# A change to a kernel

A Trainium2 kernel in raw Bass. Each change is traced through the code before it is run; then its result is given, and at the end why.

## The inputs

From the reference program:

~~~python
D_MODEL = 1024
BATCH = 1
SEQ = 256
DEPTH = 2
N_MIXERS = 2
N_EVEN = (DEPTH + 1) // 2
N_ODD = DEPTH // 2
NORM_EPS = 1e-6
RWKV_HEAD_DIM = 64
RWKV_HEADS = D_MODEL // RWKV_HEAD_DIM
LORA_DECAY = 64
LORA_AAA = 64
LORA_MV = 32
LORA_GATE = 160
LNX_EPS = 64e-5
N_SHIFT_MIX = 6
S5_GROUP = 16
S5_GROUPS = D_MODEL // S5_GROUP
S5_STATE = 64
S5_DT_MIN = 1e-3
S5_DT_MAX = 1e-1
S5_EIG_MAX = -1e-4
D_FF = 2816
N_EXPERTS = 8
TOP_K = 2
D_EXPERT = 3584
MOE_BLOCK = 256
kernel_name = 'rwkv7_s5_moe_hybrid'
~~~

The reference program's inputs, by name, type and shape:

~~~text
x: float32 [1, 256, 1024]
norm_mix: float32 [2, 1024]
norm_ffn: float32 [2, 1024]
final_norm: float32 [1024]
rwkv_mu: float32 [1, 6, 1024]
rwkv_w_rkv: float32 [1, 3, 1024, 1024]
rwkv_w0: float32 [1, 1024]
rwkv_w1: float32 [1, 1024, 64]
rwkv_w2: float32 [1, 64, 1024]
rwkv_a0: float32 [1, 1024]
rwkv_a1: float32 [1, 1024, 64]
rwkv_a2: float32 [1, 64, 1024]
rwkv_g1: float32 [1, 1024, 160]
rwkv_g2: float32 [1, 160, 1024]
rwkv_k_k: float32 [1, 1024]
rwkv_k_a: float32 [1, 1024]
rwkv_r_k: float32 [1, 16, 64]
rwkv_lnx_w: float32 [1, 1024]
rwkv_lnx_b: float32 [1, 1024]
rwkv_w_o: float32 [1, 1024, 1024]
rwkv_v0: float32 [0, 1024]
rwkv_v1: float32 [0, 1024, 32]
rwkv_v2: float32 [0, 32, 1024]
s5_lam_re: float32 [1, 64, 64]
s5_lam_im: float32 [1, 64, 64]
s5_log_step: float32 [1, 64]
s5_b_re: float32 [1, 64, 64, 16]
s5_b_im: float32 [1, 64, 64, 16]
s5_c_re: float32 [1, 64, 16, 64]
s5_c_im: float32 [1, 64, 16, 64]
s5_d: float32 [1, 1024]
s5_w_glu: float32 [1, 1024, 2048]
s5_b_glu: float32 [1, 2048]
ffn_gate: float32 [1, 1024, 2816]
ffn_up: float32 [1, 1024, 2816]
ffn_down: float32 [1, 2816, 1024]
moe_router: float32 [1, 1024, 8]
moe_gate: float32 [1, 8, 1024, 3584]
moe_up: float32 [1, 8, 1024, 3584]
moe_down: float32 [1, 8, 3584, 1024]
~~~

## The kernel

This version passes the check below. Parts that the changes do not touch are left out, as marked.

~~~python
from contextlib import ExitStack
import math
import numpy as np
import concourse.bass as bass
from concourse import mybir
F32 = mybir.dt.float32
I32 = mybir.dt.int32
U32 = mybir.dt.uint32
ALU = mybir.AluOpType
ACT = mybir.ActivationFunctionType
F32R = mybir.dt.float32r
AX_X = mybir.AxisListType.X
P = 128
D = 1024
T = 256
KC = D // P
HEADS, HD = 16, 64
FF, FE, NEXP = 2816, 3584, 8
STATES = 64
CH = 64
# ... lines 21 to 26 left out
NGLU = 8
NRING = 4
# ... lines 29 to 32 left out
NQ = 4
# ... lines 34 to 40 stand in the diff
          "k_k", "k_a", "r_k", "ln_w", "ln_b", "s5_d", "glu_a", "glu_b"]
C_ID, C_ONE, C_HEAD, C_M2, C_EYE, C_LVL = 0, 128, 256, 384, 512, 576
C_CUM = C_LVL + LEVELS * CH
C_IOTA = C_CUM + 128
C_TOK = C_IOTA + 128
C_E8 = C_TOK + 256
C_RST = C_E8 + 8
C_HSEL = C_RST + 512
C_SPR = C_HSEL + 64
C_END = C_SPR + 256
# ... lines 51 to 73 left out
def build(nc, xT, prm_d, con_d, wsq, wffn, wglu, wmoe, lora1_d, lora2_d, s5p_d, s5b_d, s5c_d, rout_d, out_d):
    with ExitStack() as ctx:
        base = 16512
        usable = 229368
        def at(name, shape, dt, off_kb=None, off=None):
            o = base + (int(off_kb * 1024) if off is None else off)
            n = int(np.prod(shape[1:])) * 4
            assert o + n <= usable, (name, o, n)
            return nc.alloc_sbuf_tensor_at(name, shape, dt, offset=o)
        names = {}
        def S(name):
            if name not in names:
                names[name] = ctx.enter_context(nc.semaphore(name))
            return names[name]
        RING = at("RING", [P, NRING, NARROW], F32, 0)
        RLO = at("RLO", [P, NRING, NARROW], F32R, 0)
        RHI = at("RHI", [P, 2, NARROW], F32R, 32)
# ... lines 91 to 96 left out
        CON = at("CON", [P, C_END], F32, 80)
# ... lines 98 to 133 left out
        AR = at("AR", [P, KC, 2, 2, 2, CH], F32, r(64))
        WC = at("WC", [P, KC, 4], F32, off=r(116) * 1024)
# ... lines 136 to 155 left out
        WOH = [at(f"WOH{n}", [P, NARROW], F32R, o) for n, o in enumerate((48, r(104)))]
# ... lines 157 to 163 left out
        BK = [CW[:, STEP], CW[:, 0], BK2[:, :, :, :]]
# ... lines 165 to 186 left out
        S5P = at("S5P", [P, 3, 32], F32, r(112))
# ... lines 188 to 218 stand in the diff
        head_ones = CON[:, C_HEAD:C_HEAD + P]
        def prm(name, j=None):
            o = PARAMS.index(name) * KC
            if j is None:
                return PRM[:, o:o + KC].unsqueeze(2).to_broadcast([P, KC, T])
# ... lines 224 to 226 left out
        def flat(ap):
            return ap.rearrange("p a b -> p (a b)")
        def item(n):
            return RING[:, n % NRING, :], S(f"f_in{n % NRING}"), 16 * (n // NRING + 1)
        def glu_in(t):
            if t < NRING:
# ... lines 233 to 246 stand in the diff
        RG_AT = (None, 0, 2, 1)
        G_BANK = (5, 6, 7, 3)
        W_BANK = (6, 0, 1, 2)
        SUM_BANK = (7, 7, 3, 0, 4)
        SPREAD_BANK = {0: 3, 1: 3, 2: 4, 4: 0}
# ... lines 252 to 255 left out
        def spread_scale(n, chunks):
            first = SPREAD_BANK[n]
            return PS[:, first:first + 4, 0:QT].unsqueeze(1).to_broadcast([P, chunks, 4, QT])
        halves = (slice(0, KC // 2), slice(KC // 2, KC))
        block = ctx.enter_context(nc.Block())
        def chain(eng, name):
            count = [0]
            def link(ins):
                count[0] += 1
                ins.then_inc(S(name), 1)
                eng.wait_ge(S(name), count[0])
            return link
        @block.sync
        def _(sp):
# ... lines 270 to 281 left out
            for n in range(NRING, NSQ):
                sp.wait_ge(S("used"), n - NRING + 1)
                load(n, wsq[ORDER[n]])
            for t in range(NFFN):
                if t < 2:
                    sp.wait_ge(S("used"), 13 + t)
                else:
                    sp.wait_ge(S("f_alo"), 2 * (t - 1))
                sp.dma_start(FRA[:, t % 2, :], wffn[t][:, 0:NARROW]).then_inc(S(f"fa_in{t % 2}"), 16)
                if t < 2:
                    sp.wait_ge(S("used"), 15)
                else:
                    sp.wait_ge(S("f_blo"), t - 1)
                sp.dma_start(FRB[:, t % 2, :], wffn[t][:, NARROW:WIDE]).then_inc(S(f"fb_in{t % 2}"), 16)
            sp.wait_ge(S("used"), NSQ + NFFN)
            for t in range(NGLU):
# ... lines 298 to 327 stand in the diff
                pair = slice(2 * g, 2 * g + 2)
                sp.wait_ge(S("n_out"), 24 + 2 * (g + 1))
                sp.dma_start(out_d[:, pair, :], HN[:, pair, :]).then_inc(S("out_sent"), 16)
            sp.wait_ge(S("out_sent"), 16 * NG)
        @block.scalar
        def _(act):
            def square(n, sq, chunks):
                act.activation(flat(sq[:, chunks, :]), flat(HT[:, chunks, :]), ACT.Square).then_inc(S("sq"), 1)
# ... lines 336 to 341 stand in the diff
                act.wait_ge(S(f"x_in{n}"), 16)
                square(0, XX, h)
            act.wait_ge(S("const_in"), 16)
            for j in range(KC):
                if j == KC // 2:
                    root(0)
                act.activation(HNP[:, j, 1:T + 1], HT[:, j, :], ACT.Copy, scale=prm("mix0", j)).then_inc(S("x_gain"), 1)
# ... lines 349 to 358 left out
            def weight_high(n):
# ... lines 360 to 364 left out
                for h in range(2):
                    cols = slice(h * D, (h + 1) * D)
# ... lines 367 to 545 left out
            for t in range(NFFN):
# ... lines 547 to 552 left out
                act.activation(FHH[:, t % 2, :], FHF[:, t % 2, :], ACT.Copy).then_inc(S("f_hh"), 1)
# ... lines 554 to 564 left out
            root(2)
# ... lines 566 to 588 stand in the diff
            act.wait_ge(S("t_rstd"), 1)
            for b in range(2):
                act.wait_ge(S("xt_ps"), b + 1)
                act.activation(XTOK[:, b, :], flat(PS[:, 1 + 3 * b:3 + 3 * b, :]), ACT.Copy, scale=RT[:, b, 13, 0:1])\
# ... lines 593 to 649 stand in the diff
            root(4)
        @block.tensor
        def _(pe):
            def norm_part(n, sq, part, start, stop, per=1):
                pe.wait_ge(S("sq"), (0, 2, 6, 10, 17)[n] + part + 1)
                one = ONE0[:, :] if n == 0 else ones
                for k in range(part * per, part * per + per):
                    for q in range(4):
                        mm = pe.matmul(PS[32 * q:32 * q + 32, SUM_BANK[n], 0:QT], one[:, 0:32], sq[:, k, q * QT:(q + 1) * QT],
# ... lines 659 to 1107 left out
            for g in range(NG):
# ... lines 1109 to 1115 stand in the diff
                    if part == 0 or cc == 0:
                        pe.wait_ge(S("n_out"), 16 + (c + 1 if part == 0 else KC))
                    for m in range(2):
                        for i in range(STEP):
                            for q in range(NQ):
                                first = m * T + cc * CHUNKS
                                mm = pe.matmul(PS[:, 4 * part + q, first:first + CHUNKS], BBT[STEP - 1 - i][strip(q), m, c, :],
                                               by_step(HN[strip(q), c, :])[:, :, i], start=i == 0, stop=i == STEP - 1,
                                               tile_position=(32 * q, 0), skip_group_check=True)
                                if cc == 3 and m == 1 and i == STEP - 1:
                                    mm.then_inc(S("bu_ps"), 1)
            def taps(part):
                for c in range(4 * part, 4 * part + 4):
                    pe.wait_ge(S("s_lin"), c // 2 + 1)
                    for d in range(STEP):
                        for q in range(NQ):
                            out = by_step(PS[strip(q), c // 2, c % 2 * T:(c % 2 + 1) * T])
                            pe.matmul(out[:, :, d:STEP], TAP[c // 4][strip(q), c % 4, d, :],
                                      by_step(HN[strip(q), c, :])[:, :, 0:STEP - d], start=c % 2 == 0 and d == 0, stop=False,
                                      tile_position=(32 * q, 32 * q), skip_group_check=True)
# ... lines 1136 to 1196 left out
            def turn_tokens(b, chunks):
                for k in chunks:
                    tr = pe.transpose(PS[:, 1 + 3 * b + k // 4, k % 4 * P:(k % 4 + 1) * P], HG[:, k, b * P:(b + 1) * P], ident)
# ... lines 1200 to 1202 left out
            route_part(NGLU - 1).then_inc(S("logits"), 1)
            square_part(NGLU - 1).then_inc(S("n_sum"), 1)
# ... lines 1205 to 1207 left out
            cum, m0, m1 = CON[:, C_CUM:C_CUM + P], RT[:, 0, 5, 0:8], RT[:, 1, 5, 0:8]
            pe.matmul(PS[:, 7, 0:16].rearrange("p (b e) -> p b e", b=2), cum, RT[:, :, 5, 0:8], start=True, stop=True,
                      skip_group_check=True)
# ... lines 1211 to 1266 stand in the diff
                    out = half(5 + n // 2 % 2, n % 2)
                    pe.matmul(out, OH[:, n * P:(n + 1) * P], SELT[:, :], start=True, stop=False)
# ... lines 1269 to 1291 stand in the diff
            pe.wait_ge(S("xt_sb"), 2)
            gather(0)
            pe.wait_ge(S("pos"), 1)
            block(0, True, False)
# ... lines 1296 to 1314 stand in the diff
                    mm = pe.matmul(out, OL[:, n * P:(n + 1) * P], SELT[:, :], start=False, stop=True)
                mm.then_inc(S("scat_ps"), 1)
            norm(4, SQE)
        @block.vector
        def _(dve):
            link = chain(dve, "dve_chain")
            tt, ts, stt = dve.tensor_tensor, dve.tensor_scalar, dve.scalar_tensor_tensor
            banks0, banks4 = flat(PS[:, 0:4, :]), flat(PS[:, 4:8, :])
            def scale_of_tokens(n):
                dve.wait_ge(S("n_sum"), SUMMED[n])
                ts(NT[:, 0:QT], PS[:, SUM_BANK[n], 0:QT], 1.0 / D, NORM_EPS, ALU.mult, ALU.add).then_inc(S("n_var"), 1)
# ... lines 1326 to 1704 left out
            for n in range(2 * NQ):
                if n < 2 * NQ - 1:
                    turn_by(n + 1)
# ... lines 1708 to 1723 stand in the diff
                dve.wait_ge(S("g_mul"), t + 1)
# ... lines 1725 to 1740 stand in the diff
                link(dve.max(RT[:, b, 1, 0:8], RT[:, b, 0, 0:8]))
            dve.wait_ge(S("n_sum"), SUMMED[3])
            ts(both(12, 1), PS[:, 3, 0:2].rearrange("p (b e) -> p b e", b=2), 1.0 / D, NORM_EPS, ALU.mult, ALU.add)\
# ... lines 1744 to 1757 left out
            link(stt(POS[:, :, 0:8], PS[:, 7, 0:16].rearrange("p (b e) -> p b e", b=2), 1.0, both(5), ALU.add, ALU.mult))
            def slots(col):
                for n in range(2):
                    ts(SEL[:, n, :], iota1, POS[:, n, bass.ds(col, 1)], None, ALU.is_equal).then_inc(S("sel"), 1)
# ... lines 1762 to 1771 stand in the diff
            link(tt(both(9, 1), both(8, 1), both(7, 1), ALU.mult))
# ... lines 1773 to 1867 stand in the diff
# ... lines 1868 to 1874 left out
        def _(pool):
# ... lines 1876 to 1904 left out
            for n in range(2 * NQ):
# ... lines 1906 to 1909 left out
                for x, trig in ((SPC, COS), (SPS, SIN)):
                    tt(x[:, :, :], SGS[:, v, :, :], trig[:, n:n + 1, :].to_broadcast([P, 2, T]), ALU.mult).then_inc(S("s_prod"), 1)
# ... lines 1912 to 1914 left out
                tt(PQ[:, q, 0, :], SPC[:, 0, :], SPS[:, 1, :], ALU.subtract).then_inc(S("s_prod"), 1)
# ... lines 1916 to 1922 stand in the diff
                tt(HN[:, h, :], HT[:, h, :], of_half, ALU.mult).then_inc(S("end_g"), 1)
def kernel(**inputs):
# ... lines 1925 to 1927 left out
    col = lambda v: v.reshape(KC, P).T
# ... lines 1929 to 1973 left out
~~~

## The check

Each version is built for the chip and then run in the instruction-level simulator with its race detector on. The run must end, and the outputs must be finite and agree with the reference within bounds. A version can fail by a data race, a semaphore race, a deadlock, NaN or inf, wrong values, a read of memory that it has not written, or a refusal by the build. The simulator fills memory that was never written with NaN and refuses most reads of bytes that still belong to an earlier tile.

## Change 1, to the kernel above

~~~diff
--- before.py
+++ after.py
@@ -34,7 +34,13 @@
 CHUNKS = T // STEP
 FM = FE // P
 NP = FM // 2
-PAIR_SLOT = (0, 1, 2, 3, 0, 1, 2, 0, 1, 2, 0, 1, 2, 3)
+SLOTS = 96
+STRIPS = SLOTS // 32
+GROUPS = FM * STRIPS // 4
+RA, RB = 7, 7
+LAG = 3
+MORE = 5
+GU_BANK = (0, 1, 4)
 WIDE, NARROW = 3 * D, 2 * D
 LEVELS = 6
 PARAMS = ["mix0", "mix1", "ffn0", "ffn1", "final", "mu0", "mu1", "mu2", "mu3", "mu4", "mu5", "w0", "a0",
@@ -188,31 +194,27 @@
         S5T = at("S5T", [P, 21, 32], F32, off=r(112) * 1024 + 384)
         DD = at("DD", [P, KC, 32], F32, off=r(115) * 1024 + 512)
         E32 = at("E32", [P, 32], F32, off=r(115) * 1024 + 384)
-        EXA = [at(f"EXA{n}", [P, 2, NARROW], F32, o) for n, o in enumerate((r(0), r(16), r(32), 0))]
-        EXB = [at(f"EXB{n}", [P, 2, D], F32, o) for n, o in enumerate((r(48), r(100), 16, r(64)))]
-        LOA = [at(f"LOA{n}", [P, 2, NARROW], F32R, o) for n, o in enumerate((r(0), r(16), r(32), 0))]
-        LOB = [at(f"LOB{n}", [P, 2, D], F32R, o) for n, o in enumerate((r(48), r(100), 16, r(64)))]
-        WH = at("WH", [P, 4, WIDE], F32R, 24)
-        SEL = at("SEL", [P, 2, P], F32, r(60))
-        SELT = at("SELT", [P, T], F32R, r(61))
-        MSG = at("MSG", [P, 2, P], F32, r(62))
-        MHF = at("MHF", [P, 2, P], F32, r(63))
-        XTOK = at("XTOK", [P, 2, D], F32, r(72))
-        XGH = at("XGH", [P, KC, P], F32R, r(80))
-        XGL = at("XGL", [P, KC, P], F32R, r(84))
-        MHH = at("MHH", [P, 2, P], F32R, r(88))
-        MHL = at("MHL", [P, 2, P], F32R, r(89))
-        OH = at("OH", [P, D], F32R, r(92))
-        OL = at("OL", [P, D], F32R, r(96))
-        SQE = at("SQE", [P, KC, T], F32, r(100))
+        EXA = [at(f"EXA{n}", [P, 2, NARROW], F32, o) for n, o in enumerate((r(0), r(16), r(32), 0, 16, 32, 48))]
+        EXB = [at(f"EXB{n}", [P, D], F32, o) for n, o in enumerate((r(48), r(52), r(72), r(76), r(96), r(100), 64))]
+        SEL = at("SEL", [P, 2, SLOTS], F32, r(70))
+        SELT = at("SELT", [SLOTS, T], F32R, r(71))
+        MSG = at("MSG", [P, P], F32, r(104))
+        MHF = at("MHF", [P, P], F32, off=r(104) * 1024 + 512)
+        MHT = at("MHT", [P, FM // 7 * SLOTS], F32, r(105))
+        XTOK = at("XTOK", [P, 2, D], F32, r(56))
+        XGT = at("XGT", [P, KC, SLOTS], F32, r(64))
+        OH = at("OH", [SLOTS, D], F32R, r(80))
+        OL = at("OL", [SLOTS, D], F32R, r(84))
+        OQ = at("OQ", [SLOTS, D // 4], F32, r(88))
+        SQE = at("SQE", [P, KC, T], F32, r(0))
         HG = at("HG", [P, KC, T], F32, r(80))
         RT = at("RT", [P, 2, 16, 16], F32, r(109))
-        POS = at("POS", [P, 2, 16], F32, r(111))
-        GAT = at("GAT", [P, 2, 16], F32, off=r(111) * 1024 + 128)
-        GSL = at("GSL", [P, 1], F32, off=r(111) * 1024 + 256)
-        GCOL = at("GCOL", [P, 2, 1], F32, off=r(111) * 1024 + 384)
-        META = at("META", [1, 24], I32, off=r(111) * 1024 + 416)
-        OV = at("OV", [P, 16, 8], F32, off=r(111) * 1024 + 512)
+        POS = at("POS", [P, 2, 24], F32, r(111))
+        GAT = at("GAT", [P, 2, 24], F32, off=r(111) * 1024 + 192)
+        GSL = at("GSL", [SLOTS, 1], F32, off=r(111) * 1024 + 384)
+        GCOL = at("GCOL", [P, 2, 1], F32, off=r(111) * 1024 + 416)
+        META = at("META", [1, 28], I32, off=r(111) * 1024 + 448)
+        OV = at("OV", [P, 14, 8], F32, off=r(111) * 1024 + 576)
         IDX = at("IDX", [P, 2, 8], U32, r(112))
         PS = ctx.enter_context(nc.psum_tensor("PS", [P, 8, 512], F32))
         ident, ones = CON[:, C_ID:C_ID + P], CON[:, C_ONE:C_ONE + P]
@@ -233,14 +235,16 @@
                 return S(f"f_in{t}"), 16 * (len(range(t, NSQ, NRING)) + 1)
             part = "ab"[(t - NRING) // 2]
             return S(f"f{part}_in{t % 2}"), 16 * (NFFN // 2 + 1)
-        def expert_in(part, b, n):
-            slot = PAIR_SLOT[n // 2]
-            turn = PAIR_SLOT[:n // 2].count(slot) + 1
-            return S(f"m{part}_in{slot}"), (b * PAIR_SLOT.count(slot) + turn) * 16
-        def slot_before(p):
-            return max(x for x in range(p - NP, p) if PAIR_SLOT[x % NP] == PAIR_SLOT[p])
-        def after(b, p):
-            return (b, p) if p < NP else (b + 1, p - NP)
+        def rows_in(b, p):
+            return S(f"ma_in{p % RA}"), (b * (NP // RA) + p // RA + 1) * 16
+        def down_in(b, i):
+            of_ring, turn = i % RB, (b * (FM // RB) + i // RB + 1) * 16
+            if of_ring < NRING:
+                return S(f"f_in{of_ring}"), turn + glu_in(of_ring)[1]
+            return S(f"mb_in{of_ring}"), turn
+        def pair_done(b, p):
+            return b * GROUPS + 3 * (p // 2) + 2 + p % 2
+        strip = lambda q: slice(32 * q, 32 * q + 32)
         ROUNDS = {4: (0, 0), 5: (0, 2), 6: (None, 0), 8: (1, 0), 9: (1, 2), 10: (2, 0), 11: (2, 2), 12: (3, 0), 13: (3, 2)}
         TURNED = (0, 6, 10, 14)
         Y_BANK = (4, 0, 1, 2)
@@ -298,30 +302,33 @@
                 sp.dma_start(GLUW[:, t, :], wglu[t]).then_inc(glu_in(t)[0], 16)
             def load_a(b, p, ex):
                 two = wmoe[bass.ds(ex * FM + 2 * p, 2)].rearrange("e p c -> p e c")
-                sp.dma_start(EXA[PAIR_SLOT[p]][:, :, :], two[:, :, 0:NARROW]).then_inc(expert_in("a", b, 2 * p)[0], 16)
-            def load_b(b, p, ex):
-                two = wmoe[bass.ds(ex * FM + 2 * p, 2)].rearrange("e p c -> p e c")
-                sp.dma_start(EXB[PAIR_SLOT[p]][:, :, :], two[:, :, NARROW:WIDE]).then_inc(expert_in("b", b, 2 * p)[0], 16)
+                sp.dma_start(EXA[p % RA][:, :, :], two[:, :, 0:NARROW]).then_inc(rows_in(b, p)[0], 16)
+            def load_b(b, i, ex):
+                one = wmoe[bass.ds(ex * FM + i, 1)].rearrange("e p c -> p (e c)")
+                sp.dma_start(EXB[i % RB][:, :], one[:, NARROW:WIDE]).then_inc(down_in(b, i)[0], 16)
             def load_block(b, ex, first=False):
-                for p in range(NP + 1):
+                for p in range(NP + LAG):
                     if p < NP:
-                        if not first or slot_before(p) >= 0:
-                            sp.wait_ge(S("m_ps2"), b * NP + slot_before(p) + 1)
-                        elif p == 3:
-                            sp.wait_ge(S("glu_used"), 2)
+                        if p >= RA:
+                            sp.wait_ge(S("m_gu"), pair_done(b, p - RA))
+                        elif not first:
+                            sp.wait_ge(S("m_gu"), pair_done(b - 1, p - RA + NP))
+                        elif p >= 3:
+                            sp.wait_ge(S("glu_used"), 2 * (p - 3) + 1)
                         load_a(b, p, ex)
-                    if p > 0:
-                        if not first or slot_before(p - 1) >= 0:
-                            sp.wait_ge(S("m_used"), b * NP + slot_before(p - 1) + 1)
-                        elif p == 4:
-                            sp.wait_ge(S("glu_used"), NGLU)
-                        load_b(b, p - 1, ex)
+                    if p >= LAG:
+                        for i in (2 * (p - LAG), 2 * (p - LAG) + 1):
+                            if not first or i >= RB:
+                                sp.wait_ge(S("m_used"), b * FM + i - RB + 1)
+                            elif i == RB - 1:
+                                sp.wait_ge(S("glu_used"), NGLU)
+                            load_b(b, i, ex)
             sp.wait_ge(S("yq_ps"), KC)
             load_block(0, 0, True)
             for b in range(1, NEXP - 1):
                 load_block(b, b)
             sp.wait_ge(S("meta"), 1)
-            last_block = sp.value_load(META[0:1, 0:1], min_val=NEXP - 1, max_val=NEXP + 2)
+            last_block = sp.value_load(META[0:1, 0:1], min_val=NEXP - 1, max_val=NEXP - 1 + MORE)
             with sp.Fori(NEXP - 1, last_block + 1) as b:
                 load_block(b, sp.value_load(META[0:1, bass.ds(b + 1, 1)], min_val=0, max_val=NEXP - 1))
             for g in range(NG):
@@ -336,6 +343,7 @@
             def root(n):
                 act.wait_ge(S("n_var"), SUMMED[n])
                 act.activation(NT[:, 0:QT], NT[:, 0:QT], ACT.Sqrt).then_inc(S("n_std"), 1)
+            act.sem_inc(S("o_hi"), 1)
             act.wait_ge(S("padded"), 1)
             act.activation(NT[:, 0:1], ONE0[:, 0:1], ACT.Sqrt)
             for n, h in enumerate(halves):
@@ -566,23 +574,12 @@
             for c in range(0, KC, 2):
                 act.wait_ge(S("yq_ps"), c + 2)
                 act.activation(flat(HN[:, c:c + 2, :]), PS[:, c // 2, :], ACT.Gelu_apprx_tanh).then_inc(S("s_y"), 1)
-            def hi_a(b, n):
-                act.wait_ge(*expert_in("a", b, n))
-                act.activation(WH[:, n % 4, 0:NARROW], EXA[PAIR_SLOT[n // 2]][:, n % 2, :], ACT.Copy).then_inc(S("m_ahi"), 1)
-            def hi_b(b, n):
-                act.wait_ge(*expert_in("b", b, n))
-                act.activation(WH[:, n % 4, NARROW:WIDE], EXB[PAIR_SLOT[n // 2]][:, n % 2, :], ACT.Copy).then_inc(S("m_bhi"), 1)
             for t in range(NGLU):
                 act.wait_ge(S("glu_used"), t + 1)
                 act.activation(GSG[:, t % 4, :], half(4 + t % 4, 1), ACT.Sigmoid, bias=prm("glu_b", t)).then_inc(S("g_sig"), 1)
                 if t < NGLU - 1:
                     act.wait_ge(S("h_out"), 8 + t + 1)
                     square(3, SQG, slice(t, t + 1))
-                if t in (4, 5):
-                    hi_a(0, t - 4)
-                    hi_b(0, t - 4)
-                elif t == 6:
-                    hi_a(0, 2)
             act.activation(RT[:, 0, 14, 0:1], ones[:, 0:1], ACT.Sqrt)
             act.wait_ge(S("n_var"), SUMMED[3])
             act.activation(RT[:, :, 12, 0:1], RT[:, :, 12, 0:1], ACT.Sqrt).then_inc(S("n_std"), 1)
@@ -593,57 +590,52 @@
                    .then_inc(S("xt_sb"), 1)
             act.wait_ge(S("mask"), 2)
             act.activation(RT[:, :, 7, 0:1], RT[:, :, 6, 0:1], ACT.Exp).then_inc(S("gate_exp"), 1)
+            def gate(b, g):
+                act.wait_ge(S("m_gu"), b * GROUPS + g + 1)
+                if g > 0 or not isinstance(b, int) or b > 0:
+                    act.wait_ge(S("m_mul"), b * GROUPS + g)
+                act.activation(MSG[:, :], PS[:, GU_BANK[g % 3], 0:P], ACT.Silu).then_inc(S("m_silu"), 1)
             def gathered(b):
                 act.wait_ge(S("xg_ps"), b + 2)
-                act.activation(flat(XGH[:, :, :]), flat(PS[:, 5:7, :]), ACT.Copy).then_inc(S("xg_hi"), 1)
-            def gate(b, p):
-                act.wait_ge(S("m_ps2"), b * NP + p + 1)
-                act.activation(MSG[:, :, :], PS[:, p % 2, :].rearrange("p (e t) -> p e t", e=2)[:, :, 0:P], ACT.Silu)\
-                   .then_inc(S("m_silu"), 1)
-            def turned(b, p):
-                act.wait_ge(S("ht_ps"), b * NP + p + 1)
-                act.activation(flat(MHH[:, :, :]), PS[:, 4, 0:2 * P], ACT.Copy).then_inc(S("m_hh"), 1)
-            def step(b, p, first, last):
-                fresh = first and p == 0
-                gate(b, p)
-                if p == NP - 1 and not last:
-                    gathered(b + 1)
-                if p + 2 < NP or not last:
-                    hi_a(*after(b, p + 2)[:1], 2 * after(b, p + 2)[1])
-                if p == 0 and not first:
-                    act.wait_ge(S("m_used"), b * NP)
-                    act.activation(OH[:, :], flat(PS[:, 2:4, :]), ACT.Copy, scale=GSL[:, 0:1]).then_inc(S("o_hi"), 1)
-                if p + 2 < NP or not last:
-                    hi_a(after(b, p + 2)[0], 2 * after(b, p + 2)[1] + 1)
-                turned(b, p)
-                if p + 1 < NP or not last:
-                    if not fresh:
-                        act.wait_ge(S("m_used"), b * NP + p)
-                    for e in range(2):
-                        hi_b(after(b, p + 1)[0], 2 * after(b, p + 1)[1] + e)
-                if p == 3:
-                    act.wait_ge(S("selt_ps"), b + 1)
-                    act.activation(SELT[:, :], PS[:, 7, 0:T], ACT.Copy).then_inc(S("selt"), 1)
+                act.activation(flat(XGT[:, halves[1], :]), PS[:, 6, 0:4 * SLOTS], ACT.Copy).then_inc(S("xg_act"), 1)
+            def turned(b, g):
+                act.wait_ge(S("ht_ps"), b * GROUPS + g + 1)
+                act.activation(MHT[:, g % 3 * P:(g % 3 + 1) * P], PS[:, 7, 384:512], ACT.Copy).then_inc(S("m_ht"), 1)
+            def out_high(blocks):
+                act.wait_ge(S("m_used"), blocks * FM)
+                act.activation(OH[:, 0:768], flat(PS[:, 2:4, :])[0:SLOTS, 0:768], ACT.Copy, scale=GSL[:, 0:1]).then_inc(S("o_hi"), 1)
+                act.wait_ge(S("o_q"), blocks * STRIPS)
+                act.activation(OH[:, 768:D], OQ[:, :], ACT.Copy, scale=GSL[:, 0:1]).then_inc(S("o_hi"), 1)
             def steps(b, first, last):
-                for p in range(NP):
-                    step(b, p, first, last)
+                for g in range(GROUPS):
+                    if g > 0 or not first:
+                        turned(b, g - 1)
+                    gate(b, g)
+                    if g == 0 and not first:
+                        out_high(b)
+                    if g == GROUPS - 1 and not last:
+                        gathered(b + 1)
+                    if g == 6:
+                        act.wait_ge(S("selt_ps"), b + 1)
+                        act.activation(SELT[:, :], PS[0:SLOTS, 7, 0:T], ACT.Copy).then_inc(S("selt"), 1)
             act.wait_ge(S("xg_ps"), 1)
-            act.activation(flat(XGH[:, halves[0], :]), PS[:, 5, :], ACT.Copy).then_inc(S("xg_hi"), 1)
-            act.wait_ge(S("xg_ps"), 2)
-            act.activation(flat(XGH[:, halves[1], :]), PS[:, 6, :], ACT.Copy).then_inc(S("xg_hi"), 1)
-            hi_a(0, 3)
+            act.activation(flat(XGT[:, halves[1], :]), PS[:, 6, 0:4 * SLOTS], ACT.Copy).then_inc(S("xg_act"), 1)
             steps(0, True, False)
             for b in range(1, NEXP - 2):
                 steps(b, False, False)
             act.wait_ge(S("meta"), 1)
-            last_block = act.value_load(META[0:1, 0:1], min_val=NEXP - 1, max_val=NEXP + 2)
+            last_block = act.value_load(META[0:1, 0:1], min_val=NEXP - 1, max_val=NEXP - 1 + MORE)
             with act.Fori(NEXP - 2, last_block) as b:
                 steps(b, False, False)
             steps(last_block, False, True)
+            turned(last_block, GROUPS - 1)
             act.activation(NT[:, 0:1], ones[:, 0:1], ACT.Sqrt)
-            for n in range(2):
+            for n in range(STRIPS):
                 act.wait_ge(S("end_ps"), n + 1)
-                act.activation(OH[:, n * 512:(n + 1) * 512], PS[:, 2 + n, :], ACT.Copy, scale=GSL[:, 0:1]).then_inc(S("o_hi"), 1)
+                act.activation(OH[:, n * 256:(n + 1) * 256], flat(PS[:, 2:4, :])[0:SLOTS, n * 256:(n + 1) * 256], ACT.Copy,
+                               scale=GSL[:, 0:1]).then_inc(S("o_hi"), 1)
+            act.wait_ge(S("o_q"), last_block * STRIPS + STRIPS)
+            act.activation(OH[:, 768:D], OQ[:, :], ACT.Copy, scale=GSL[:, 0:1]).then_inc(S("o_hi"), 1)
             for n, h in enumerate(halves):
                 act.wait_ge(S("h_moe"), 2 * last_block + n + 3)
                 square(4, SQE, h)
@@ -1109,7 +1101,6 @@
                 norm_part(2, SQ2, g, g == 0, g == NG - 1, 2)
             spread_rows(2)
             by_step = lambda x: x.rearrange("p (n i) -> p n i", i=STEP)
-            strip = lambda q: slice(32 * q, 32 * q + 32)
             def drive(part):
                 for cc in range(4):
                     c = 4 * part + cc
@@ -1211,56 +1202,61 @@
             pe.matmul(PS[:, 7, 8:16], ones, m0, start=False, stop=True, skip_group_check=True).then_inc(S("logits"), 1)
             pe.matmul(PS[:, 0, 32:40], ones, m0, start=True, stop=False)
             pe.matmul(PS[:, 0, 32:40], ones, m1, start=False, stop=True).then_inc(S("logits"), 1)
-            def gate_up(b, p, turn_of=None):
-                pe.wait_ge(S("m_alo"), b * FM + 2 * p + 2)
+            def gate_up(b, g, turn_of=None):
+                quad, r = divmod(g, 3)
+                if r < 2:
+                    pe.wait_ge(*rows_in(b, 2 * quad + r))
                 for k in range(KC):
                     if k == KC // 2 and turn_of:
                         turn(*turn_of)
-                    elif k == KC // 2:
-                        pe.wait_ge(S("xg_lo"), 2)
-                    cols = slice(k * T, (k + 1) * T)
-                    hi, lo = WH[:, 2 * (p % 2):2 * (p % 2) + 2, cols], LOA[PAIR_SLOT[p]][:, :, cols]
-                    for m, (x, w) in enumerate(((XGH, hi), (XGH, lo), (XGL, hi))):
-                        mm = pe.matmul(PS[:, p % 2, :], x[:, k, :], w, start=k == 0 and m == 0, stop=k == KC - 1 and m == 2)
-                mm.then_inc(S("m_ps2"), 1)
-            def turn(b, p):
-                pe.wait_ge(S("m_mul"), b * NP + p + 1)
-                for e in range(2):
-                    tr = pe.transpose(PS[:, 4, e * P:(e + 1) * P], MHF[:, e, :], ident)
-                tr.then_inc(S("ht_ps"), 1)
-            def down_part(p, e, c, start, stop):
-                cols = slice(c * 512, (c + 1) * 512)
-                hi, lo = WH[:, (2 * p + e) % 4, NARROW + c * 512:NARROW + (c + 1) * 512], LOB[PAIR_SLOT[p % NP]][:, e, cols]
-                for m, (x, w) in enumerate(((MHH, hi), (MHH, lo), (MHL, hi))):
-                    mm = pe.matmul(PS[:, 2 + c, :], x[:, e, :], w, start=start and m == 0, stop=stop and m == 2,
-                                   skip_group_check=True)
+                    for a in range(4):
+                        e, s = divmod(4 * r + a, STRIPS)
+                        mm = pe.matmul(PS[strip(a), GU_BANK[r], 0:T], XGT[:, k, strip(s)],
+                                       EXA[(2 * quad + e // 2) % RA][:, e % 2, k * T:(k + 1) * T], start=k == 0, stop=k == KC - 1,
+                                       tile_position=(0, 32 * a), skip_group_check=True)
+                mm.then_inc(S("m_gu"), 1)
+            def turn(b, g):
+                pe.wait_ge(S("m_mul"), b * GROUPS + g + 1)
+                for a in range(4):
+                    mm = pe.matmul(PS[strip(a), 7, 384:512], MHF[:, strip(a)], ident, start=True, stop=True,
+                                   tile_position=(0, 32 * a), skip_group_check=True)
+                mm.then_inc(S("ht_ps"), 1)
+            def down_region(i, r, start, stop):
+                for a in range(4):
+                    quarter, s = (r, a) if a < STRIPS else (STRIPS, r)
+                    mm = pe.matmul(PS[strip(a), 2 + r // 2, r % 2 * 256:(r % 2 + 1) * 256],
+                                   MHT[:, i % 4 * SLOTS + 32 * s:i % 4 * SLOTS + 32 * s + 32],
+                                   EXB[i % RB][:, quarter * 256:(quarter + 1) * 256], start=start and r != 1, stop=stop,
+                                   tile_position=(0, 32 * a), skip_group_check=True)
                 return mm
-            def down(b, p):
-                pe.wait_ge(S("m_blo"), b * FM + 2 * p + 2)
-                pe.wait_ge(S("m_hl"), b * NP + p + 1)
-                for e in range(2):
-                    for c in range(2):
-                        mm = down_part(p, e, c, p == 0 and e == 0, p % NP == NP - 1 and e == 1)
+            def down(b, i):
+                pe.wait_ge(*down_in(b, i))
+                for r in range(STRIPS):
+                    mm = down_region(i, r, i == 0, i == FM - 1)
                 mm.then_inc(S("m_used"), 1)
+            def downs_after(b, g):
+                pe.wait_ge(S("m_ht"), b * GROUPS + g + 1)
+                quad, r = divmod(g, 3)
+                for i in ((0,), (1,), (2, 3))[r]:
+                    down(b, 4 * quad + i)
             def gather(b):
                 pe.wait_ge(S("sel"), 3 * b + 2)
                 for k in range(KC):
                     for n in range(2):
-                        mm = pe.matmul(PS[:, 5 + k // 4, k % 4 * P:(k % 4 + 1) * P], XTOK[:, n, k * P:(k + 1) * P],
-                                       SEL[:, n, :], start=n == 0, stop=n == 1)
-                    if isinstance(b, int) and b == 0 and k == KC // 2 - 1:
-                        mm.then_inc(S("xg_ps"), 1)
+                        for a in range(4):
+                            first = k * P + 32 * a
+                            mm = pe.matmul(PS[strip(a), 5 + k // 4, k % 4 * SLOTS:(k % 4 + 1) * SLOTS], XTOK[:, n, first:first + 32],
+                                           SEL[:, n, :], start=n == 0, stop=n == 1, tile_position=(0, 32 * a), skip_group_check=True)
                 mm.then_inc(S("xg_ps"), 1)
             def slots_back(b):
                 pe.wait_ge(S("sel"), 3 * b + 3)
                 for n in range(2):
-                    pe.transpose(PS[:, 7, n * P:(n + 1) * P], SEL[:, n, :], ident)
+                    pe.transpose(PS[0:SLOTS, 7, n * P:(n + 1) * P], SEL[:, n, :], ident)
                 for n in range(2):
-                    mm = pe.matmul(PS[:, 7, T:T + 1], SEL[:, n, :], GCOL[:, n, :], start=n == 0, stop=n == 1,
+                    mm = pe.matmul(PS[0:SLOTS, 7, T:T + 1], SEL[:, n, :], GCOL[:, n, :], start=n == 0, stop=n == 1,
                                    skip_group_check=True)
                 mm.then_inc(S("selt_ps"), 1)
             def scatter(blocks, part):
-                pe.wait_ge(S("o_lo"), blocks)
                 if part == 1:
                     pe.wait_ge(S("h_moe"), 2 * blocks + 1)
                 for n in range(4 * part, 4 * part + 4):
@@ -1269,23 +1265,27 @@
                     mm = pe.matmul(out, OL[:, n * P:(n + 1) * P], SELT[:, :], start=False, stop=True)
                 mm.then_inc(S("scat_ps"), 1)
             def block(b, first, last):
-                pe.wait_ge(S("xg_lo"), 1 if first else b + 2)
-                for p in range(NP):
-                    if p > 0:
-                        gate_up(b, p, (b, p - 1))
-                        if p == 1 and not first:
+                pe.wait_ge(S("xg_act"), 1 if first else b + 1)
+                pe.wait_ge(S("xg_dve"), 1 if first else b + 1)
+                for g in range(GROUPS):
+                    if g == 0 and first:
+                        gate_up(b, 0)
+                    elif g == 0:
+                        gate_up(b, 0, (b, -1))
+                        pe.wait_ge(S("m_ht"), b * GROUPS)
+                        for i in (FM - 2, FM - 1):
+                            down(b - 1, i)
+                    else:
+                        gate_up(b, g, (b, g - 1))
+                        if g == 1 and not first:
+                            pe.wait_ge(S("o_lo"), 2 * b)
                             scatter(b, 0)
-                        down(b, p - 1)
-                        if p == 1 and not first:
+                        downs_after(b, g - 1)
+                        if g == 2 and not first:
                             scatter(b, 1)
-                    elif first:
-                        gate_up(b, 0)
-                    else:
-                        gate_up(b, 0, (b, -1))
-                        down(b, -1)
-                    if p == 3:
+                    if g == 5:
                         slots_back(b)
-                    if p == NP - 2 and not last:
+                    if g == GROUPS - 4 and not last:
                         if not first:
                             pe.wait_ge(S("h_moe"), 2 * b + 2)
                         gather(b + 1)
@@ -1296,19 +1296,20 @@
             for b in range(1, NEXP - 2):
                 block(b, False, False)
             pe.wait_ge(S("meta"), 1)
-            last_block = pe.value_load(META[0:1, 0:1], min_val=NEXP - 1, max_val=NEXP + 2)
+            last_block = pe.value_load(META[0:1, 0:1], min_val=NEXP - 1, max_val=NEXP - 1 + MORE)
             with pe.Fori(NEXP - 2, last_block) as b:
                 block(b, False, False)
             block(last_block, False, True)
-            turn(last_block, NP - 1)
-            pe.wait_ge(S("m_blo"), last_block * FM + FM)
-            pe.wait_ge(S("m_hl"), last_block * NP + NP)
-            for c in range(2):
-                for e in range(2):
-                    mm = down_part(NP - 1, e, c, False, e == 1)
+            turn(last_block, GROUPS - 1)
+            pe.wait_ge(S("m_ht"), last_block * GROUPS + GROUPS)
+            for i in (FM - 2, FM - 1):
+                pe.wait_ge(*down_in(last_block, i))
+            for r in range(STRIPS):
+                for i in (FM - 2, FM - 1):
+                    mm = down_region(i, r, False, i == FM - 1)
                 mm.then_inc(S("end_ps"), 1)
             for part in range(2):
-                pe.wait_ge(S("o_lo"), last_block + part + 1)
+                pe.wait_ge(S("o_lo"), 2 * last_block + part + 1)
                 for n in range(4 * part, 4 * part + 4):
                     out = half((5, 0)[part] + n // 2 % 2, n % 2)
                     pe.matmul(out, OH[:, n * P:(n + 1) * P], SELT[:, :], start=True, stop=False)
@@ -1708,16 +1709,6 @@
                 scan(n)
                 if n < 2 * NQ - 1:
                     rotate(n + 1)
-            def lo_a(b, n):
-                dve.wait_ge(S("m_ahi"), b * FM + n + 1)
-                slot = PAIR_SLOT[n // 2]
-                tt(LOA[slot][:, n % 2, :], EXA[slot][:, n % 2, :], WH[:, n % 4, 0:NARROW].bitcast(F32), ALU.subtract)\
-                    .then_inc(S("m_alo"), 1)
-            def lo_b(b, n):
-                dve.wait_ge(S("m_bhi"), b * FM + n + 1)
-                slot = PAIR_SLOT[n // 2]
-                tt(LOB[slot][:, n % 2, :], EXB[slot][:, n % 2, :], WH[:, n % 4, NARROW:WIDE].bitcast(F32), ALU.subtract)\
-                    .then_inc(S("m_blo"), 1)
             for t in range(NGLU):
                 dve.wait_ge(S("g_sig"), t + 1)
                 stt(GHF[:, t % 4, :], half(4 + t % 4, 0), prm("glu_a", t), GSG[:, t % 4, :], ALU.add, ALU.mult).then_inc(S("g_mul"), 1)
@@ -1725,16 +1716,11 @@
                 tt(HT[:, t, :], HT[:, t, :], GHF[:, t % 4, :], ALU.add).then_inc(S("h_out"), 1)
                 dve.wait_ge(S("h_out"), 8 + t + 1)
                 ts(HG[:, t, :], HT[:, t, :], prm("ffn1", t), None, ALU.mult).then_inc(S("hg"), 1)
-                if t in (4, 5):
-                    lo_a(0, t - 4)
-                    lo_b(0, t - 4)
-                elif t == 6:
-                    lo_a(0, 2)
             tt(SQG[:, NGLU - 1, :], HT[:, NGLU - 1, :], HT[:, NGLU - 1, :], ALU.mult).then_inc(S("hg"), 1)
             both = lambda n, w=8: RT[:, :, n, 0:w]
             wide = lambda n, c=0: RT[:, :, n, c:c + 1].to_broadcast([P, 2, 8])
             iota8 = CON[:, C_E8:C_E8 + 8].unsqueeze(1).to_broadcast([P, 2, 8])
-            iota1 = CON[:, C_TOK:C_TOK + P]
+            iota1 = CON[:, C_TOK:C_TOK + SLOTS]
             dve.wait_ge(S("logits"), 1)
             link(dve.tensor_copy(both(0), PS[:, 0, 0:16].rearrange("p (b e) -> p b e", b=2)))
             for b in range(2):
@@ -1762,10 +1748,12 @@
             def slot_gates(col):
                 dve.tensor_copy(GCOL[:, :, :], GAT[:, :, bass.ds(col, 1)]).then_inc(S("sel"), 1)
             slots(0)
-            v = lambda n, w=8: OV[0:1, n, 0:w]
+            over, rank, pick = OV[0:1, 0:2, :], OV[0:1, 2:4, :], OV[0:1, 4:6, :]
             dve.wait_ge(S("logits"), 3)
-            ts(v(0), PS[0:1, 0, 32:40], float(P), None, ALU.is_gt).then_inc(S("pos"), 1)
-            link(ts(POS[:, :, 8:16], POS[:, :, 0:8], -float(P), None, ALU.add))
+            ts(OV[0:1, 0, :], PS[0:1, 0, 32:40], float(SLOTS), None, ALU.is_gt).then_inc(S("pos"), 1)
+            ts(OV[0:1, 1, :], PS[0:1, 0, 32:40], float(2 * SLOTS), None, ALU.is_gt).then_inc(S("pos"), 1)
+            for n in (1, 2):
+                link(ts(POS[:, :, 8 * n:8 * n + 8], POS[:, :, 0:8], -float(n * SLOTS), None, ALU.add))
             dve.wait_ge(S("gate_exp"), 1)
             link(ts(both(8, 1), both(7, 1), 1.0, None, ALU.add))
             link(dve.reciprocal(both(8, 1), both(8, 1)))
@@ -1773,95 +1761,92 @@
             link(tt(both(10), both(3), wide(8), ALU.mult))
             link(tt(both(11), both(4), wide(9), ALU.mult))
             link(tt(GAT[:, :, 0:8], both(10), both(11), ALU.add))
-            link(dve.tensor_copy(GAT[:, :, 8:16], GAT[:, :, 0:8]))
+            for n in (1, 2):
+                link(dve.tensor_copy(GAT[:, :, 8 * n:8 * n + 8], GAT[:, :, 0:8]))
             slot_gates(0)
             def blocks_in_order():
-                link(dve.tensor_tensor_scan(v(1), CON[0:1, C_ONE:C_ONE + 8], v(0), 0.0, ALU.mult, ALU.add))
-                link(tt(v(1), v(1), v(0), ALU.mult))
-                link(dve.tensor_reduce(OV[0:1, 4, 0:1], v(0), AX_X, ALU.add))
-                link(ts(OV[0:1, 4, 0:1], OV[0:1, 4, 0:1], float(NEXP - 1), None, ALU.add))
-                for k in range(3):
-                    link(ts(v(3), v(1), float(k + 1), None, ALU.is_equal))
-                    link(tt(v(3), v(3), CON[0:1, C_E8:C_E8 + 8], ALU.mult))
-                    link(dve.tensor_reduce(OV[0:1, 2, k:k + 1], v(3), AX_X, ALU.add))
-                link(ts(OV[0:1, 2, 4:7], OV[0:1, 2, 0:3], float(NEXP), None, ALU.add))
-                link(dve.tensor_copy(META[0:1, 0:1], OV[0:1, 4, 0:1]))
+                wide_row = lambda x: x.rearrange("p a b -> p (a b)")
+                experts = CON[0:1, C_E8:C_E8 + 8].unsqueeze(1).to_broadcast([1, 2, 8])
+                link(dve.tensor_tensor_scan(wide_row(rank), CON[0:1, C_ONE:C_ONE + 16], wide_row(over), 0.0, ALU.mult, ALU.add))
+                link(tt(rank, rank, over, ALU.mult))
+                link(dve.tensor_reduce(OV[0:1, 8, 0:1], wide_row(over), AX_X, ALU.add))
+                link(ts(OV[0:1, 8, 0:1], OV[0:1, 8, 0:1], float(NEXP - 1), None, ALU.add))
+                for k in range(MORE):
+                    link(ts(wide_row(pick), wide_row(rank), float(k + 1), None, ALU.is_equal))
+                    link(tt(OV[0:1, 6:8, :], pick, experts, ALU.mult))
+                    link(dve.tensor_reduce(OV[0:1, 9, k:k + 1], wide_row(OV[0:1, 6:8, :]), AX_X, ALU.add))
+                    link(tt(wide_row(pick), wide_row(pick), CON[0:1, C_TOK + 7:C_TOK + 23], ALU.mult))
+                    link(dve.tensor_reduce(OV[0:1, 10, k:k + 1], wide_row(pick), AX_X, ALU.add))
+                link(dve.tensor_copy(META[0:1, 0:1], OV[0:1, 8, 0:1]))
                 link(dve.tensor_copy(META[0:1, 1:9], CON[0:1, C_E8:C_E8 + 8]))
-                link(dve.tensor_copy(META[0:1, 9:12], OV[0:1, 2, 0:3]))
-                link(dve.tensor_copy(META[0:1, 12:20], CON[0:1, C_E8:C_E8 + 8]))
-                dve.tensor_copy(META[0:1, 20:23], OV[0:1, 2, 4:7]).then_inc(S("meta"), 1)
-            def product(b, p):
-                dve.wait_ge(S("m_silu"), b * NP + p + 1)
-                tt(MHF[:, :, :], MSG[:, :, :], PS[:, p % 2, :].rearrange("p (e t) -> p e t", e=2)[:, :, P:2 * P], ALU.mult)\
-                    .then_inc(S("m_mul"), 1)
-            def turned(b, p):
-                dve.wait_ge(S("m_hh"), b * NP + p + 1)
-                tt(flat(MHL[:, :, :]), PS[:, 4, 0:2 * P], flat(MHH[:, :, :]).bitcast(F32), ALU.subtract).then_inc(S("m_hl"), 1)
+                link(dve.tensor_copy(META[0:1, 9:9 + MORE], OV[0:1, 9, 0:MORE]))
+                link(dve.tensor_copy(META[0:1, 14:22], CON[0:1, C_E8:C_E8 + 8]))
+                dve.tensor_copy(META[0:1, 22:22 + MORE], OV[0:1, 10, 0:MORE]).then_inc(S("meta"), 1)
+            def product(b, g):
+                dve.wait_ge(S("m_silu"), b * GROUPS + g + 1)
+                if g > 0 or not isinstance(b, int) or b > 0:
+                    dve.wait_ge(S("ht_ps"), b * GROUPS + g)
+                tt(MHF[:, :], MSG[:, :], PS[:, GU_BANK[g % 3], P:2 * P], ALU.mult).then_inc(S("m_mul"), 1)
             def gathered(b):
-                dve.wait_ge(S("xg_hi"), b + 2)
-                tt(flat(XGL[:, :, :]), flat(PS[:, 5:7, :]), flat(XGH[:, :, :]).bitcast(F32), ALU.subtract).then_inc(S("xg_lo"), 1)
+                dve.wait_ge(S("xg_ps"), b + 2)
+                dve.tensor_copy(flat(XGT[:, halves[0], :]), PS[:, 5, 0:4 * SLOTS]).then_inc(S("xg_dve"), 1)
+            def last_quarter(n):
+                dve.tensor_copy(OQ[strip(n), :], flat(PS[:, 2:4, :])[96:128, n * 256:(n + 1) * 256]).then_inc(S("o_q"), 1)
             def out_low(blocks):
-                dve.wait_ge(S("o_hi"), blocks)
-                stt(OL[:, :], flat(PS[:, 2:4, :]), GSL[:, 0:1], OH[:, :].bitcast(F32), ALU.mult, ALU.subtract)\
+                dve.wait_ge(S("m_used"), blocks * FM)
+                for n in range(STRIPS):
+                    last_quarter(n)
+                dve.wait_ge(S("o_hi"), 2 * blocks)
+                stt(OL[:, 0:768], flat(PS[:, 2:4, :])[0:SLOTS, 0:768], GSL[:, 0:1], OH[:, 0:768].bitcast(F32), ALU.mult, ALU.subtract)\
                     .then_inc(S("o_lo"), 1)
+                dve.wait_ge(S("o_hi"), 2 * blocks + 1)
+                stt(OL[:, 768:D], OQ[:, :], GSL[:, 0:1], OH[:, 768:D].bitcast(F32), ALU.mult, ALU.subtract).then_inc(S("o_lo"), 1)
             def add(blocks, part):
                 h = halves[part]
                 dve.wait_ge(S("scat_ps"), 2 * blocks + 1 + part)
                 tt(flat(HT[:, h, :]), flat(HT[:, h, :]), flat(PS[:, 5:7, :]), ALU.add).then_inc(S("h_moe"), 1)
-            def step(b, p, first, last):
-                product(b, p)
-                if p == NP - 1 and not last:
-                    gathered(b + 1)
-                if p == 1 and not first:
-                    add(b, 0)
-                more_a, more_b = p + 2 < NP or not last, p + 1 < NP or not last
-                if more_a:
-                    lo_a(after(b, p + 2)[0], 2 * after(b, p + 2)[1])
-                if p == 0 and not first:
-                    out_low(b)
-                if p == 1 and not first:
-                    add(b, 1)
-                if more_a:
-                    lo_a(after(b, p + 2)[0], 2 * after(b, p + 2)[1] + 1)
-                turned(b, p)
-                if more_b:
-                    for e in range(2):
-                        lo_b(after(b, p + 1)[0], 2 * after(b, p + 1)[1] + e)
-                if p == 3:
-                    dve.wait_ge(S("selt"), b + 1)
-                    dve.tensor_copy(GSL[:, :], PS[:, 7, T:T + 1]).then_inc(S("gsl"), 1)
-                if p == 4 and not last:
-                    dve.wait_ge(S("gsl"), b + 1)
-                    col = b + 1 if isinstance(b, int) else \
-                        dve.value_load(META[0:1, bass.ds(b + 13, 1)], min_val=0, max_val=2 * NEXP - 1)
-                    slots(col)
-                    slot_gates(col)
             def steps(b, first, last):
-                for p in range(NP):
-                    step(b, p, first, last)
-                    if p == 5 and first:
-                        dve.wait_ge(S("pos"), 1)
+                for g in range(GROUPS):
+                    product(b, g)
+                    if g == 0 and not first:
+                        out_low(b)
+                    if g in (1, 2) and not first:
+                        add(b, g - 1)
+                    if g == 6:
+                        dve.wait_ge(S("selt"), b + 1)
+                        dve.tensor_copy(GSL[:, :], PS[0:SLOTS, 7, T:T + 1]).then_inc(S("gsl"), 1)
+                    if g == 8 and not last:
+                        dve.wait_ge(S("gsl"), b + 1)
+                        col = b + 1 if isinstance(b, int) else \
+                            dve.value_load(META[0:1, bass.ds(b + 15, 1)], min_val=0, max_val=3 * NEXP - 1)
+                        slots(col)
+                        slot_gates(col)
+                    if g == 9 and first:
+                        dve.wait_ge(S("pos"), 2)
                         blocks_in_order()
-            dve.wait_ge(S("xg_hi"), 1)
-            tt(flat(XGL[:, halves[0], :]), PS[:, 5, :], flat(XGH[:, halves[0], :]).bitcast(F32), ALU.subtract)\
-                .then_inc(S("xg_lo"), 1)
-            dve.wait_ge(S("xg_hi"), 2)
-            tt(flat(XGL[:, halves[1], :]), PS[:, 6, :], flat(XGH[:, halves[1], :]).bitcast(F32), ALU.subtract)\
-                .then_inc(S("xg_lo"), 1)
-            lo_a(0, 3)
+                    if g == GROUPS - 1 and not last:
+                        gathered(b + 1)
+            dve.wait_ge(S("xg_ps"), 1)
+            dve.tensor_copy(flat(XGT[:, halves[0], :]), PS[:, 5, 0:4 * SLOTS]).then_inc(S("xg_dve"), 1)
             steps(0, True, False)
             for b in range(1, NEXP - 2):
                 steps(b, False, False)
             dve.wait_ge(S("meta"), 1)
-            last_block = dve.value_load(META[0:1, 0:1], min_val=NEXP - 1, max_val=NEXP + 2)
+            last_block = dve.value_load(META[0:1, 0:1], min_val=NEXP - 1, max_val=NEXP - 1 + MORE)
             with dve.Fori(NEXP - 2, last_block) as b:
                 steps(b, False, False)
             steps(last_block, False, True)
-            for n in range(2):
-                dve.wait_ge(S("o_hi"), last_block + n + 1)
-                cols = slice(n * 512, (n + 1) * 512)
-                stt(OL[:, cols], PS[:, 2 + n, :], GSL[:, 0:1], OH[:, cols].bitcast(F32), ALU.mult, ALU.subtract)\
-                    .then_inc(S("o_lo"), 1)
+            for n in range(STRIPS):
+                dve.wait_ge(S("end_ps"), n + 1)
+                last_quarter(n)
+            for n in range(STRIPS):
+                dve.wait_ge(S("o_hi"), 2 * last_block + n + 2)
+                cols = slice(n * 256, (n + 1) * 256)
+                low = stt(OL[:, cols], flat(PS[:, 2:4, :])[0:SLOTS, cols], GSL[:, 0:1], OH[:, cols].bitcast(F32), ALU.mult, ALU.subtract)
+                if n == 1:
+                    low.then_inc(S("o_lo"), 1)
+            dve.wait_ge(S("o_hi"), 2 * last_block + STRIPS + 2)
+            stt(OL[:, 768:D], OQ[:, :], GSL[:, 0:1], OH[:, 768:D].bitcast(F32), ALU.mult, ALU.subtract).then_inc(S("o_lo"), 1)
             for n, h in enumerate(halves):
                 dve.wait_ge(S("scat_ps"), 2 * last_block + 3 + n)
                 bank = (5, 0)[n]
@@ -1916,7 +1901,7 @@
                 tt(PQ[:, q, 1, :], SPS[:, 0, :], SPC[:, 1, :], ALU.add).then_inc(S("s_prod"), 1)
             gain = PARAMS.index("final") * KC
             pool.wait_ge(S("meta"), 1)
-            last_block = pool.value_load(META[0:1, 0:1], min_val=NEXP - 1, max_val=NEXP + 2)
+            last_block = pool.value_load(META[0:1, 0:1], min_val=NEXP - 1, max_val=NEXP - 1 + MORE)
             for n, h in enumerate(halves):
                 pool.wait_ge(S("h_moe"), 2 * last_block + n + 3)
                 of_half = PRM[:, gain + 4 * n:gain + 4 * n + 4].unsqueeze(2).to_broadcast([P, KC // 2, T])
~~~

### Trace

1. Diff, in order.
- Constants: SLOTS=96, STRIPS=3, GROUPS=28*3/4=21, RA=RB=7, LAG=3, MORE=5, GU_BANK (0,1,4).
- Buffers: seven EXA (16 KiB), seven EXB (4 KiB), MHT, XGT, OQ, smaller SEL/SELT/OH/OL, wider POS/GAT/META. WH, LOA and LOB are gone.
- Helpers `rows_in`, `down_in`, `pair_done`; `down_in` reuses `f_in0..3`.
- Sync: loads follow `m_gu`, `m_used`, `glu_used`.
- Scalar: initial `sem_inc(o_hi)`, then `gate`, `gathered`, `turned`, `out_high`, and the tail.
- Tensor: column-tiled fp32 matmuls in banks 0, 1, 4, 2, 3, 7; gather in 5, 6.
- Vector: `pos` to 2, overflow ranking, `last_quarter`, `out_low`, tail. Pool: only the bound.

2. Tiling. Group g has quad,r. r=0 gives e,s = (0,0)(0,1)(0,2)(1,0); r=1 gives e=1,1,2,2; r=2 gives e=2,3,3,3. Pair 2*quad is needed from r=0 and pair 2*quad+1 from r=1, which is what `if r < 2: pe.wait_ge(*rows_in(b, 2 * quad + r))` waits for. Last quad 6 uses pairs 12 and 13. The turned group lands at column 32*(3e+s) = 96e+32s, the slice `i % 4 * SLOTS + 32 * s`. Indices agree.

3. Row ring. `pair_done(0,0)`=2 and `pair_done(0,1)`=3: groups 0,1 for the even pair, group 2 for the odd. Pair 7 reloads slot 0 after m_gu>=2. Block 1 pair 0 waits pair_done(0,7)=0+9+2+1=12, groups 9 to 11 done. `ma_in0` rises by 32 a block, matching `b * (NP // RA)`. Each reload follows consumption.

4. Does gate_up(g+3) overwrite a bank still read? gate_up(g+2) contains turn(g+1), which waits for product g+1; product g is earlier in Vector's FIFO. MHF is guarded by `ht_ps >= b*GROUPS+g`, MSG by `m_mul`. MHT: turned(g) needs turn(g), behind downs_after(g-1) on the PE; readers of the old third end with downs_after(g-2). All hold.

5. Bank 0 at the start. Vector now reads `PS[0:1, 0, 32:40]` twice, yet the PE keeps `pe.wait_ge(S("pos"), 1)`. Could gate_up(0), columns 0:256 of bank 0, overtake the second read? block(0) also waits `xg_dve >= 1`, incremented by a Vector copy issued after both reads. Vector is strict FIFO, so that closes it.

6. o_hi: starts at 1; block b leaves 2b then 2b+1; `out_low` waits 2b and 2b+1. Tail: 2L+2, +3, +4, then 2L+5 = `2 * last_block + STRIPS + 2`. o_lo: 2 per block, tail 2L+1 at n==1 and 2L+2. In `out_high`, Scalar reads partitions 0:96 of banks 2,3 while Vector reads 96:128: different quadrants. Scalar waits for `o_q`, given before Vector waits for o_hi, so there is no cycle.

7. down_region: r=0 starts bank 2, r=1 does not, r=2 starts bank 3. The zero region is bank by quadrant, so r=1 overwrites cleared bits without erasing r=0. Quarter 3, strip r goes to partitions 96:128, and `last_quarter(n)` moves it to strip n.

8. Overflow: at most five extra blocks (five experts of 97 make 485 of 512). META columns 22:27 fit 28; b=7 reads column 22. `C_TOK+7` gives 8.. if the iota starts at 1, as `iota1` suggests.

9. First loads against the GLU weights. EXA3 (0-16 KiB) waits glu_used>=1, EXA4>=3, EXA5>=5, EXA6>=7, EXB6 (64 KiB)>=8. GLUW's address is left out; 8 KiB tiles from 8 KiB would fit each of these bounds and the old ones. The bytes raise no fault from printed lines.

10. The semaphores of those loads. `down_in` returns `S(f"f_in{of_ring}"), turn + glu_in(of_ring)[1]` for of_ring<4. GLU tile t<4 signals the same `f_in{t}`. At p=3, `sp.wait_ge(S("glu_used"), 1)` proves only tile 0 consumed. Then load_b(0) uses f_in0, which is fine, and load_b(1) issues on f_in1 while GLU tile 1 may still be in flight or awaited.
Let V be glu_in(1)'s value. The PE waits f_in1>=V for tile 1; both that DMA and EXB1's add 16 to it. Does anything order them? Inside `load_block` Sync does no other wait up to there: i=1 is neither >= RB nor RB-1. The same occurs at p=4: glu_used>=3, load_b(3) on f_in3, tile 3 unproved.
The Trainium skill, in its DMA page, says completion is not FIFO per issuing engine, and that two DMAs in flight on one semaphore let a wait pass before the earlier has fully landed. So the wait for tile 1 can be met by mixed increments. The PE's GLU loop is left out; an early wait on f_in1 before tile 0's `glu_used` would save it, and no printed line shows one.

11. Bank 7. It now holds SELT (0:256), the gate column 256, and the turned group (384:512). At g=6 Scalar issues gate(6), then copies `PS[0:SLOTS, 7, 0:T]`. gate(6) releases product(6), which releases turn(b,6), writing bank 7 strips 0..3. Nothing makes turn(6) wait for `selt`, nor for Vector's `gsl` copy. Columns are disjoint, bank and quadrants are the same: the Trainium skill's PSUM page calls that a collision. Timing may hide it behind half of gate_up(7).

12. Tail. `end_ps`=1 comes after r=0, bank 2 columns 0:256. Scalar then reads bank 2 partitions 0:96 and Vector reads 96:128 while the PE writes r=1 into columns 256:512 of the same bank, all strips. This is a second unordered same-bank access, near certain in time, but late in the run.

13. Operands: `OQ[strip(n)]` from 96:128 starts at legal quadrants; PE outputs start at 32a with `tile_position=(0, 32 * a)`; fp32 outputs stay in one bank. SEL is rewritten at g=8 after `gsl`. gather(b+1) waits h_moe 2b+2. XGT is rewritten after gate(20), hence after gate_up(20).

14. Weighing. Data flow and counts hold. Met first is the shared f_in1/f_in3 semaphore in the first expert loads, unordered on every schedule by the printed waits; the bank 7 and bank 2 overlaps come after it. The forecast is a semaphore race, with the bank conflicts as the next most likely report, and a pass only if the left-out GLU waits or the checker's granularity excuse them.

Verdict before the run: it fails with a semaphore race (chance of passing: 36 in 100).

### Result

The version failed with a data race.

~~~text
PsumBankConflict: PSUM bank conflict (core 0): PE WRITE(PS) and the earlier DVE READ(PS) both use PSUM bank 7, partitions 0-31, and nothing orders them: the earlier instruction is DVE instruction #694 and engine PE is only synchronized with DVE instructions through #693.
Prior Instruction I-20240 : DVE TensorCopy wait:S[selt]>=1 out=[dt.float32@GSL_190_set:[[1, 96], [1, 1]]] in=[dt.float32@PS_set+3840:[[4096, 96], [1, 1]]]  update:S[gsl]++1
Current Instruction I-9044 :  PE Matmult wait:S[m_mul]>=7 out=[dt.float32@PS_set+3968:[[4096, 32], [1, 128]]] in=[dt.float32@CON_58_set:[[2312, 128], [1, 128]], dt.float32@MHF_178_set:[[128, 128], [1, 32]]] start_tensor_calc=True stop_tensor_calc=True tile_size=(128, 32) tile_position=(0, 0) 
~~~

## Trying a fix

Step 11 found it: DVE #694 is the GSL copy from bank 7, PE's write is turn(b, 6), and m_mul>=7 reaches only product(6), #693. A `gsl` wait there also covers the `selt` read. Step 12's bank 2 overlap and the tail's ACT-DVE reads need the same care.

~~~diff
--- before.py
+++ after.py
@@ -632,5 +632,5 @@
             act.activation(NT[:, 0:1], ones[:, 0:1], ACT.Sqrt)
             for n in range(STRIPS):
-                act.wait_ge(S("end_ps"), n + 1)
+                act.wait_ge(S("end_ps"), max(n + 1, 2))
                 act.activation(OH[:, n * 256:(n + 1) * 256], flat(PS[:, 2:4, :])[0:SLOTS, n * 256:(n + 1) * 256], ACT.Copy,
                                scale=GSL[:, 0:1]).then_inc(S("o_hi"), 1)
@@ -1218,4 +1218,6 @@
             def turn(b, g):
                 pe.wait_ge(S("m_mul"), b * GROUPS + g + 1)
+                if g == 6:
+                    pe.wait_ge(S("gsl"), b + 1)
                 for a in range(4):
                     mm = pe.matmul(PS[strip(a), 7, 384:512], MHF[:, strip(a)], ident, start=True, stop=True,
@@ -1838,8 +1840,8 @@
             steps(last_block, False, True)
             for n in range(STRIPS):
-                dve.wait_ge(S("end_ps"), n + 1)
+                dve.wait_ge(S("end_ps"), max(n + 1, 2))
                 last_quarter(n)
             for n in range(STRIPS):
-                dve.wait_ge(S("o_hi"), 2 * last_block + n + 2)
+                dve.wait_ge(S("o_hi"), 2 * last_block + max(n, 1) + 2)
                 cols = slice(n * 256, (n + 1) * 256)
                 low = stt(OL[:, cols], flat(PS[:, 2:4, :])[0:SLOTS, cols], GSL[:, 0:1], OH[:, cols].bitcast(F32), ALU.mult, ALU.subtract)
~~~

The copy behind `gsl` itself waits for `selt`, so turn(b, 6) follows both reads. Their source, slots_back, precedes it on the PE, so no cycle arises. In the tail, bank 2 is read only after both its regions are written, and Vector's low parts follow Scalar's reads there. Counts still end at 2L+5 and three. The chief risk is a later fault that the early stop hid, in the runtime loop or the overflow blocks. Chance of passing: 76 in 100.

The patched version deadlocked.

~~~text
DeadlockException: Deadlock detected!
simulate(): machine quiescent with 9 timeline(s) still parked — deadlock:
  Core 0: PE waits for ACT, ACT waits for PE.
  The program has branches, so an instruction said to be still to come may never run.
  Core 0: PE is stuck at I-9869 (EventSemaphore, just before kernel.py:1214): xg_act (Sem195) is 1 and must be >= 2. ACT I-2141 (Activation, kernel.py:600) would add 1, but ACT is stuck at it; 6 more instructions would add to it.
  Core 0: ACT is stuck at I-2141 (Activation, kernel.py:600): xg_ps (Sem194) is 2 and must be >= 3. PE I-10966 (Matmult, kernel.py:1250) would add 1, but comes 1040 instructions after I-9869, where PE is stuck; 5 more instructions would add to it.
[cut]
~~~

### A second try, on top of the first

The first fault is gone and another that it hid now shows: the PE passed block 0 and waits at block 1 for `xg_act` of 2, while Scalar's `gathered(1)` waits for `xg_ps` of 3. The old `gather(0)` added twice, after each half of its chunks; the change deleted the first of these, so now each gather adds one. After `gather(0)` and `gather(1)` the count is 2, and `gather(2)` stands behind the PE's own wait. `gathered(b)` therefore needs `b + 1`, but the change kept `b + 2` on Scalar and wrote the same on Vector, which would never have given `xg_dve` either. Lowering both waits suits the single sum over four column tiles. The message is cut after those two engines.

~~~diff
--- before.py
+++ after.py
@@ -597,5 +597,5 @@
                 act.activation(MSG[:, :], PS[:, GU_BANK[g % 3], 0:P], ACT.Silu).then_inc(S("m_silu"), 1)
             def gathered(b):
-                act.wait_ge(S("xg_ps"), b + 2)
+                act.wait_ge(S("xg_ps"), b + 1)
                 act.activation(flat(XGT[:, halves[1], :]), PS[:, 6, 0:4 * SLOTS], ACT.Copy).then_inc(S("xg_act"), 1)
             def turned(b, g):
@@ -1791,5 +1791,5 @@
                 tt(MHF[:, :], MSG[:, :], PS[:, GU_BANK[g % 3], P:2 * P], ALU.mult).then_inc(S("m_mul"), 1)
             def gathered(b):
-                dve.wait_ge(S("xg_ps"), b + 2)
+                dve.wait_ge(S("xg_ps"), b + 1)
                 dve.tensor_copy(flat(XGT[:, halves[0], :]), PS[:, 5, 0:4 * SLOTS]).then_inc(S("xg_dve"), 1)
             def last_quarter(n):
~~~

With one increment a gather, `gathered(b)` meets exactly the total after gather(b). Both copies then release block b, whose waits are already `b + 1`; the next increment follows those waits, so no semaphore race arises. Blocks from 1 onward run for the first time: `out_high`, `out_low`, the scatter and the runtime columns were counted and agree. The tail and the left-out starting values of `scat_ps` and `h_moe` remain the chief risk. Chance of passing: 80 in 100.

The patched version passed the check.

The run confirms that the waits at each place together pass; the patched version was not run on a chip. The patch cures both faults: the `gsl` wait orders both bank 7 reads, and `b + 1` matches the gathers. The tail hunks were not tested alone. Given up are `turn(b, 6)` running beside those reads, the first bank 2 reads running beside the write of its second region, and Vector's first low part running beside Scalar's read of that second region.

## Why change 1 failed

The deciding rule is in the message and in the Trainium skill's PSUM page: two engines need ordering per bank and quadrant, whatever the columns. Before the change, turns were in bank 4 and slots in bank 7, so these reads had no turn beside them.

By that page an actual overlap on a chip raises `PSUM_COLLISION` and can spoil the read. No run here measures how often these two would overlap.

The second fault has its own rule, which is arithmetic: a wait can ask only for a total that its producer reaches without waiting for what the waiter does after that wait.

The trace in hindsight. Step 11 found this pair, but step 14 ranked it below step 10: "the bank 7 and bank 2 overlaps come after it". Step 10 could not settle whether an earlier wait protects `f_in1`, since the PE's GLU loop is not printed, yet step 14 forecast a semaphore race there. The patched version keeps those loads and passes the check, so that forecast was wrong; what orders the loads, if a left-out line does, is not shown. "Timing may hide it" in step 11 was no ground for ranking either: the checker asks for order, and every printed wait leaves the pair unordered.

Step 12's bank 2 overlap is sound by the printed waits, though no run reported it. It missed a neighbour: Vector's first low part reads bank 2 while Scalar may be reading its next region there. The patched version orders both.

Step 14's "Data flow and counts hold" is false: no step counted `xg_ps`. The first try's run showed the deadlock that follows, at the start of block 1 and later than the reported race.

To carry over. When a change moves a PE output into a PSUM bank that already holds other results, list every Scalar and Vector access, read or write, to that bank in the quadrants that the output touches. Check that the waits order the PE write before or after each access itself, not merely against the instruction before it on the same queue, even where the columns are disjoint. When a change removes an increment, recount every wait on that semaphore.
